# A change to a kernel

A Trainium2 kernel in Tile for eight cores. Each change is traced through the code before it is run; then its result is given, and at the end why.

## The inputs

From the reference program:

~~~python
D_MODEL = 1024
BATCH = 1
SEQ = 2048
DEPTH = 1
HEAD_DIM = 64
SWA_HEADS = 8
SWA_KV_HEADS = 2
SWA_GROUP = SWA_HEADS // SWA_KV_HEADS
WINDOW = 128
ATTN_BLOCK = 128
HG_HEADS = 4
HG_DK = 64
HG_DV = 64
HG_CHUNK = 16
MEM_LEN = 256
MEM_HEADS = 4
N_BUCKETS = 32
MAX_DISTANCE = 128
N_EXPERTS = 16
N_GROUPS = 4
EXPERTS_PER_GROUP = N_EXPERTS // N_GROUPS
TOP_K = 2
D_EXPERT = 512
MOE_BLOCK = 256
LN_EPS = 1e-5
RMS_EPS = 1e-6
ALPHA = (2 * DEPTH) ** 0.25
BETA = (8 * DEPTH) ** -0.25
SPLITS = (SWA_HEADS * HEAD_DIM, SWA_KV_HEADS * HEAD_DIM, SWA_KV_HEADS * HEAD_DIM,
          HG_HEADS * HG_DK, HG_HEADS * HG_DK, HG_HEADS * HG_DV, HG_HEADS * HG_DV,
          MEM_HEADS * HEAD_DIM)
IN_WIDTH = sum(SPLITS)
MIX_WIDTH = SWA_HEADS * HEAD_DIM + HG_HEADS * HG_DV + MEM_HEADS * HEAD_DIM
kernel_name = "hybrid_swa_hgrn2_memory_moe_deepnorm"
_drawn_inputs = setup_float32
def setup_float32(seed: int = 0) -> dict:
    key = jax.random.key(0)
    ks = jax.random.split(key, 20)
    def normal(k, shape, scale):
        return jax.random.normal(k, shape, jnp.float32) * scale
    col_scale = jnp.concatenate([jnp.full((wd,), s, jnp.float32) for wd, s in
                                 zip(SPLITS, (1.0, 1.0, BETA, 1.0, 1.0, BETA, 1.0, 1.0))])
    mem_scale = jnp.concatenate([jnp.ones((MEM_HEADS * HEAD_DIM,), jnp.float32),
                                 jnp.full((MEM_HEADS * HEAD_DIM,), BETA, jnp.float32)])
    return {
        "x": normal(ks[0], (BATCH, SEQ, D_MODEL), 1.0),
        "mem": normal(ks[1], (BATCH, MEM_LEN, D_MODEL), 1.0),
        "w_in": normal(ks[2], (DEPTH, D_MODEL, IN_WIDTH), D_MODEL ** -0.5) * col_scale,
        "b_in": normal(ks[3], (DEPTH, IN_WIDTH), 0.02),
        "w_mem_kv": normal(ks[4], (DEPTH, D_MODEL, 2 * MEM_HEADS * HEAD_DIM), D_MODEL ** -0.5) * mem_scale,
        "attn_sinks": normal(ks[5], (DEPTH, SWA_HEADS), 0.5),
        "rel_bias": normal(ks[6], (N_BUCKETS, SWA_HEADS), 0.5),
        "hgrn_lb_logits": normal(ks[7], (DEPTH, HG_HEADS * HG_DK), 1.0),
        "hgrn_norm": 1.0 + normal(ks[8], (DEPTH, HG_DV), 0.02),
        "w_out": normal(ks[9], (DEPTH, MIX_WIDTH, D_MODEL), MIX_WIDTH ** -0.5 * BETA),
        "ln1_g": 1.0 + normal(ks[10], (DEPTH, D_MODEL), 0.02),
        "ln1_b": normal(ks[11], (DEPTH, D_MODEL), 0.02),
        "w_router": normal(ks[12], (D_MODEL, N_EXPERTS), D_MODEL ** -0.5),
        "router_bias": normal(ks[13], (N_EXPERTS,), 0.01),
        "w_gate": normal(ks[14], (DEPTH, N_EXPERTS, D_MODEL, D_EXPERT), D_MODEL ** -0.5),
        "w_up": normal(ks[15], (DEPTH, N_EXPERTS, D_MODEL, D_EXPERT), D_MODEL ** -0.5),
        "w_down": normal(ks[16], (DEPTH, N_EXPERTS, D_EXPERT, D_MODEL), D_EXPERT ** -0.5 * BETA),
        "ln2_g": 1.0 + normal(ks[17], (DEPTH, D_MODEL), 0.02),
        "ln2_b": normal(ks[18], (DEPTH, D_MODEL), 0.02),
    }
def setup_float32(seed=0):
    import zlib
    import numpy as np
    out = dict(_drawn_inputs(seed))
    spreads = {}
    factors = {'attn_sinks': 8.0, 'hgrn_norm': 5.371, 'ln2_g': 2.879, 'ln2_b': 2.903}
    for name, (base, spread) in spreads.items():
        noise = np.random.default_rng([zlib.crc32(name.encode()), seed]).standard_normal(out[name].shape)
        drawn = base * np.exp(spread * noise) if base else spread * noise
        out[name] = __import__('jax').numpy.asarray(drawn.astype(out[name].dtype))
    for name, factor in factors.items():
        out[name] = (out[name] * factor).astype(out[name].dtype)
    return out
def setup_inputs():
    return {k: jnp.asarray(v).astype(jnp.bfloat16) for k, v in setup_float32(0).items()}
~~~

## The kernel

This version passes the check below. Parts that the changes do not touch are left out, as marked.

~~~python
import math
import ml_dtypes
import numpy as np
import concourse.bass as bass
from concourse import mybir
from concourse.replica_groups import get_cc_xor_peer_info
F32 = mybir.dt.float32
BF16 = mybir.dt.bfloat16
U8 = mybir.dt.uint8
AF = mybir.ActivationFunctionType
OP = mybir.AluOpType
AX = mybir.AxisListType
RG = [list(range(8))]
ALPHA = 2.0 ** 0.25
LN_EPS = 1e-5
RMS_EPS = 1e-6
NEG = -1.0e30
CAP = 32
SUB = CAP // 2
LEVELS = (128, 64, 32, 16)
MESH = ("core_a", "core_b", "hbm")
def input_shard_spec():
    return {
        "w_gate": (None, MESH, None, None),
        "w_up": (None, MESH, None, None),
        "w_down": (None, MESH, None, None),
    }
LATE = 27136
class _Bump:
    def __init__(self, pool, base):
        self.pool, self.cur, self.off = pool, base, {}
    def tile(self, shape, dtype, name, tag=None, bufs=1):
        key = tag or name
        if key not in self.off:
            n = int(np.prod(shape[1:])) * mybir.dt.size(dtype)
            self.off[key] = self.cur
            self.cur += bufs * (-(-n // 32) * 32)
        return self.pool.tile(shape, dtype, name=name, tag=key, bufs=bufs, offset=self.off[key])
def _bucket_onehot():
    d = np.arange(128)
    large = 16 + (np.log(np.maximum(d, 1).astype(np.float32) / np.float32(16)) / math.log(8.0) * 16).astype(np.int32)
    b = np.where(d < 16, d, np.minimum(large, 31))
    oh = np.zeros((32, 128), np.float32)
    oh[b, d] = 1.0
    return oh
def _level_masks():
    s = np.arange(128)[:, None]
    t = np.arange(128)[None, :]
    out = []
    for z in LEVELS:
        h = z // 2
        out.append((s // z == t // z) & (s % z < h) & (t % z >= h))
    out.append((s // 8 == t // 8) & (s <= t))
    return np.stack(out, 1).astype(np.uint8)
def _flags():
    f = np.zeros((8, 128, 16), np.float32)
    for c in range(8):
        f[c, :, 0:8] = (np.arange(8) < c)[None, :]
        f[c, :, 8] = NEG if c == 0 else -NEG
    return f
def kernel(tc, ins, outs):
# ... lines 62 to 64 left out
    def const(arr, name):
        return nc.inline_tensor(np.ascontiguousarray(arr), name=name)
# ... lines 67 to 80 left out
    f_dram = nc.dram_tensor("f_dram", [8, 16384], BF16)
    from contextlib import ExitStack
    ctx = ExitStack()
    with ctx:
        per = ctx.enter_context(tc.sbuf_pool(name="per", bufs=1))
        psum = ctx.enter_context(tc.psum_pool(name="psum", bufs=8))
        def ps(dt=F32):
            if dt == F32:
                return psum.tile([128, 512], F32, name="ps", tag="ps")
            return psum.tile([128, 1024], BF16, name="psb", tag="ps")
        ev = [0]
        def evac(out_ap, in_ap, scale=None):
            ev[0] += 1
            if ev[0] % 2:
                if scale is None:
                    nc.vector.tensor_copy(out_ap, in_ap)
                else:
                    nc.vector.tensor_scalar(out_ap, in_ap, float(scale), None, OP.mult)
            else:
                nc.scalar.activation(out_ap, in_ap, AF.Copy, scale=1.0 if scale is None else float(scale))
        mm = nc.tensor.matmul
        ident = per.tile([128, 128], BF16, name="ident")
        tri = per.tile([128, 128], BF16, name="tri")
        ones = per.tile([128, 384], BF16, name="ones")
        flags = per.tile([128, 16], F32, name="flags")
        xr = per.tile([128, 3, 1024], BF16, name="xr")
        w_out = per.tile([128, 8, 1024], BF16, name="w_out", tag="w_out")
        wg0 = per.tile([128, 8, 512], BF16, name="wg0", tag="wg0")
        wu0 = per.tile([128, 8, 512], BF16, name="wu0", tag="wu0")
        wd0 = per.tile([128, 4, 1024], BF16, name="wd0")
        lnp = per.tile([128, 4, 1024], BF16, name="lnp")
        wrb = per.tile([128, 8, 16], BF16, name="wrb")
        rb = per.tile([128, 16], BF16, name="rb")
        nhalf = per.tile([128, 8], F32, name="nhalf")
        iota = per.tile([128, CAP], BF16, name="iota")
        mix = per.tile([128, 2, 1024], BF16, name="mix")
        nc.scalar.preload_act_table_set("natural_log_exp_and_others")
        nc.vector.memset(ones[:], 1.0)
        nc.vector.memset(nhalf[:], -0.5)
        nc.gpsimd.iota(iota[:], [[1, CAP]], base=0, channel_multiplier=0, allow_small_or_imprecise_dtypes=True)
        x = ins["x"]
        ld = nc.sync.dma_start
        ld(out=ident[:], in_=c_ident[:, :])
        ld(out=xr[:, 1, :], in_=x[0, bass.ds(pid * 256, 128), :])
        ld(out=xr[:, 2, :], in_=x[0, bass.ds(pid * 256 + 128, 128), :])
        arena = ctx.enter_context(tc.sbuf_pool(name="arena", bufs=1))
        lt = _Bump(arena, 0)
        fr = _Bump(arena, LATE)
        bk = _Bump(arena, LATE)
        bx = _Bump(arena, 0)
        w_in = per.tile([128, 8, 2048], BF16, name="w_in", tag="w_in")
        bpad = fr.tile([128, 2048], BF16, name="bpad")
        nc.gpsimd.memset(bpad[:], 0.0)
        nc.gpsimd.dma_start(out=bpad[0:1, :], in_=ins["b_in"][0:1, :])
        w_in_d = ins["w_in"][0, :, :].rearrange("(k p) c -> p k c", p=128)
        def load_win(lo, hi):
            ld(out=w_in[:, :, lo:hi], in_=w_in_d[:, :, lo:hi])
        load_win(1024, 1280)
        oh = fr.tile([32, 128], BF16, name="oh")
        ld(out=oh[:], in_=c_oh[:, :])
        rel = fr.tile([32, 8], BF16, name="rel")
# ... lines 142 to 146 left out
        nw = fr.tile([128, 64], BF16, name="nw")
        ld(out=nw[:], in_=ins["hgrn_norm"][0:1, :].to_broadcast([128, 64]))
        load_win(512, 768)
        swap = fr.tile([128, 128], BF16, name="swap")
        ld(out=swap[:], in_=c_swap[:, :])
        load_win(0, 512)
        masks = fr.tile([128, 5, 128], U8, name="masks")
        ld(out=masks[:], in_=c_mask[:, :, :])
        sink = fr.tile([128, 8], BF16, name="sink")
        ld(out=sink[:], in_=ins["attn_sinks"][0:1, :].to_broadcast([128, 8]))
        load_win(1792, 2048)
        lnr = per.tile([128, 128], BF16, name="lnr")
# ... lines 159 to 162 left out
        wo_own = fr.tile([128, 1024], BF16, name="wo_own")
# ... lines 164 to 166 left out
        alid = per.tile([128, 2, 128], BF16, name="alid")
        ld(out=alid[:], in_=c_alid[:, :, :])
        memr = fr.tile([128, 2, 1024], BF16, name="memr")
        ld(out=memr[:], in_=ins["mem"][0, :, :].rearrange("(t p) d -> p t d", p=128))
        wmem = fr.tile([128, 8, 512], BF16, name="wmem")
        ld(out=wmem[:], in_=ins["w_mem_kv"][0, :, :].rearrange("(k p) c -> p k c", p=128))
        selt = lt.tile([128, 12, 128], BF16, name="selt")
        ld(out=selt[:], in_=c_sel[:, :, :])
        ql = fr.tile([128, 5, 4, 128], BF16, name="ql")
        kl = fr.tile([128, 5, 4, 128], BF16, name="kl")
        nc.gpsimd.memset(ql[:], 0.0)
        nc.gpsimd.memset(kl[:], 0.0)
        kTz = lt.tile([128, 2, 2, 384], BF16, name="kTz")
        nc.gpsimd.memset(kTz[:], 0.0)
        sbd = fr.tile([128, 4, 128], BF16, name="sbd")
        nc.gpsimd.memset(sbd[:], 0.0)
        sc = fr.tile([128, 2, 4, 128], BF16, name="sc")
        nc.gpsimd.memset(sc[:], 0.0)
        mkz = lt.tile([128, 4, 256], BF16, name="mkz")
        nc.gpsimd.memset(mkz[:], 0.0)
        nmb = fr.tile([128, 2, 128], BF16, name="nmb")
# ... lines 188 to 193 left out
        tb = fr.tile([128, 8, 128], BF16, name="tb")
# ... lines 195 to 206 left out
        circ = fr.tile([128, 8, 128], BF16, name="circ")
# ... lines 208 to 211 left out
        xT = per.tile([128, 8, 384], BF16, name="xT")
        for t in (1, 2, 0):
# ... lines 214 to 216 left out
            evac(xT[:, :, t * 128 : (t + 1) * 128], p[:].rearrange("p (k q) -> p k q", k=8))
        def proj_T(o_ap, lhs, lhs_b, lo, hi):
            mm(o_ap, lhsT=lhs_b, rhs=ones[:, 0 : hi - lo] if hi - lo <= 256 else None, start=True, stop=False)
            for k in range(8):
                mm(o_ap, lhsT=lhs(k), rhs=xT[:, k, lo:hi], start=False, stop=(k == 7))
        def proj_R(o_ap, t, lo, hi):
            mm(o_ap, lhsT=ones[:, 0:128], rhs=bpad[:, lo:hi], start=True, stop=False)
            for k in range(8):
                mm(o_ap, lhsT=xT[:, k, t * 128 : (t + 1) * 128], rhs=w_in[:, k, lo:hi], start=False, stop=(k == 7))
        pf = ps()
        for ct in range(2):
            c0 = 1024 + ct * 128
            proj_T(pf[:, ct * 256 : ct * 256 + 256], lambda k: w_in[:, k, c0 : c0 + 128], bpad[:, c0 : c0 + 128], 128, 384)
        fab = fr.tile([128, 512], F32, name="fab", tag="t2", bufs=3)
        lf = fr.tile([128, 512], F32, name="lf")
        lkk = fr.tile([128, 512], F32, name="lkk", tag="t2", bufs=3)
        nc.scalar.activation(fab[:], pf[:], AF.Abs)
        nc.scalar.activation(fab[:], fab[:], AF.Exp, scale=-1.0)
        nc.scalar.activation(fab[:], fab[:], AF.Ln, bias=1.0)
        nc.vector.scalar_tensor_tensor(lf[:], pf[:], 0.0, fab[:], OP.min, OP.subtract)
        nc.vector.tensor_tensor(lkk[:], lf[:], pf[:], OP.subtract)
        nc.vector.tensor_scalar(lf[:], lf[:], -20.0, None, OP.max)
        bcum = fr.tile([128, 4, 128], F32, name="bcum")
        onesf = fr.tile([128, 128], F32, name="onesf")
# ... lines 241 to 245 left out
        kb = fr.tile([128, 4, 128], F32, name="kb")
        nc.vector.tensor_tensor(kb[:], lkk[:].rearrange("p (u t) -> p u t", u=4), bcum[:], OP.subtract)
        pq = ps()
        for ct in range(2):
            c0 = 768 + ct * 128
            proj_T(pq[:, ct * 256 : ct * 256 + 256], lambda k: w_in[:, k, c0 : c0 + 128], bpad[:, c0 : c0 + 128], 128, 384)
        qth = fr.tile([128, 512], F32, name="qth", tag="t2", bufs=3)
        qq = fr.tile([128, 4, 128], F32, name="qq")
# ... lines 254 to 257 left out
        vh = fr.tile([128, 2, 256], BF16, name="vh")
        gs = fr.tile([128, 2, 256], F32, name="gs")
        gth = fr.tile([128, 2, 256], F32, name="gth", tag="t2", bufs=3)
# ... lines 261 to 272 left out
        qT = lt.tile([128, 4, 256], BF16, name="qT")
        vaug = lt.tile([128, 3, 2, 65], BF16, name="vaug")
# ... lines 275 to 296 left out
        gb = per.tile([128, 16], F32, name="gb")
        gbb = per.tile([128, 16], BF16, name="gbb")
# ... lines 299 to 302 left out
        wrf = per.tile([128, 8, 16], F32, name="wrf")
        wr2 = per.tile([128, 8, 32], BF16, name="wr2")
        wra = per.tile([128, 8, 32], BF16, name="wra")
        nc.gpsimd.tensor_tensor(wrf[:], wrb[:], gb[:, 0:8].unsqueeze(2).to_broadcast([128, 8, 16]), OP.mult)
        nc.gpsimd.tensor_copy(wr2[:, :, 0:16], wrf[:])
        nc.gpsimd.tensor_tensor(wr2[:, :, 16:32], wrf[:], wr2[:, :, 0:16], OP.subtract)
        nc.gpsimd.tensor_scalar(wrf[:], wrf[:], ALPHA, None, OP.mult)
        nc.gpsimd.tensor_copy(wra[:, :, 0:16], wrf[:])
        nc.gpsimd.tensor_tensor(wra[:, :, 16:32], wrf[:], wra[:, :, 0:16], OP.subtract)
        def qk_tmp():
            return (
                fr.tile([128, 512], F32, name="qe", tag="qe", bufs=2),
                fr.tile([128, 512], F32, name="ke", tag="ke", bufs=2),
            )
        for li, z in enumerate(LEVELS):
# ... lines 318 to 325 left out
            kev = ke[:, 0:256].rearrange("p (n z) -> p n z", z=h)
            nc.vector.tensor_tensor(qev, bv[:, :, h:z], ref, OP.subtract)
            nc.gpsimd.tensor_tensor(kev, kv[:, :, 0:h], ref, OP.add)
            nc.scalar.activation(qev, qev, AF.Exp)
# ... lines 330 to 337 left out
        ref = bv[:, :, 3:4].to_broadcast([128, 64, 8])
        nc.vector.tensor_tensor(qe[:].rearrange("p (n z) -> p n z", z=8), bv, ref, OP.subtract)
        nc.gpsimd.tensor_tensor(
            ke[:].rearrange("p (n z) -> p n z", z=8), kb[:].rearrange("p u (n z) -> p (u n) z", z=8), ref, OP.add
# ... lines 342 to 347 left out
        qb = fr.tile([128, 4, 128], BF16, name="qb")
# ... lines 349 to 351 left out
        kpe = fr.tile([128, 4, 128], F32, name="kpe", tag="t2", bufs=3)
        kp = fr.tile([128, 4, 128], BF16, name="kp")
        kpe_done = nc.gpsimd.tensor_tensor(kpe[:], kb[:], bcum[:, :, 127:128].to_broadcast([128, 4, 128]), OP.add)
        nc.scalar.activation(kp[:], kpe[:], AF.Exp)
        dd = fr.tile([128, 4], F32, name="dd")
# ... lines 357 to 360 left out
        kpt = fr.tile([128, 4, 128], BF16, name="kpt")
# ... lines 362 to 366 left out
        ud = fr.tile([128, 4, 64], F32, name="ud")
# ... lines 368 to 370 left out
        msg = fr.tile([128, 2, 65], F32, name="msg")
# ... lines 372 to 376 left out
        allmsg = fr.tile([128, 8, 2, 65], F32, name="allmsg")
        with tc.collective(replica_groups=RG, shared_outs=[allmsg[:]], sems=1) as cc:
            (r,) = cc.sems
            inc = cc.remote_dma_broadcast_einops(allmsg[:], msg[:], remote_sem=r, repeat="R p c f -> S p R c f")
            cc.wait_inc(r, inc, acquire=[allmsg[:]])
            sent = cc.last_trigger
        def ld(out, in_):
            i = nc.sync.dma_start(out=out, in_=in_)
            tc.add_manual_dep(
                i.ins, sent.ins.name, mybir.DependencyInfo(mybir.DependencyClass.Sync, mybir.DependencyReason.DATA), reason="after send"
            )
        def load_expert(e, g, u, d):
            ld(out=g, in_=ins["w_gate"][0, e].rearrange("(k p) c -> p k c", p=128))
            ld(out=u, in_=ins["w_up"][0, e].rearrange("(k p) c -> p k c", p=128))
            ld(out=d, in_=ins["w_down"][0, e].rearrange("(k p) c -> p k c", p=128))
        ld(out=w_out[:], in_=ins["w_out"][0, :, :].rearrange("(k p) c -> p k c", p=128))
        load_expert(0, wg0[:], wu0[:], wd0[:])
        for i, nm_ in enumerate(("ln1_g", "ln1_b", "ln2_g", "ln2_b")):
            ld(out=lnp[:, i, :], in_=ins[nm_][0:1, :].to_broadcast([128, 1024]))
        for li in range(5):
            for par in range(2):
# ... lines 398 to 414 left out
        biasc = lt.tile([128, 8, 128], BF16, name="biasc")
        biasp = lt.tile([128, 8, 128], BF16, name="biasp")
        biasp0 = fr.tile([128, 8, 128], BF16, name="biasp0")
        with tc.issue_after(kpe_done.ins):
            nc.gpsimd.affine_select(
                out=biasc[:], in_=circ[:], pattern=[[0, 8], [1, 128]], compare_op=OP.is_ge, fill=NEG, base=0,
# ... lines 421 to 425 left out
            )
        with tc.issue_after(msg_done.ins):
            nc.vector.tensor_scalar(biasp0[:], biasp[:], flags[:, 8:9], None, OP.min)
        mx = fr.tile([128, 2, 12], F32, name="mx")
        esk = lt.tile([128, 2, 8], F32, name="esk")
        nmT = lt.tile([128, 2, 128], BF16, name="nmT")
# ... lines 432 to 447 left out
        dm = fr.tile([128, 8, 2], F32, name="dm")
        fb = flags[:, 0:8].unsqueeze(2).to_broadcast([128, 8, 2])
        nc.vector.scalar_tensor_tensor(dm[:], allmsg[:, :, :, 64], -1.0, fb, OP.add, OP.mult)
        nc.vector.tensor_scalar(dm[:], dm[:], 1.0, None, OP.add)
        for ct in range(2):
# ... lines 453 to 455 left out
        sin = fr.tile([128, 2, 2, 64], F32, name="sin")
# ... lines 457 to 468 left out
        mqT = fr.tile([128, 2, 256], BF16, name="mqT")
# ... lines 470 to 474 left out
        memT = fr.tile([128, 8, 256], BF16, name="memT")
# ... lines 476 to 491 left out
        mva = lt.tile([128, 2, 4, 65], BF16, name="mva")
# ... lines 493 to 501 left out
        woT = fr.tile([128, 8, 128], BF16, name="woT", tag="t2", bufs=3)
# ... lines 503 to 506 left out
        brow = per.tile([128, 16], F32, name="brow")
        csum = per.tile([128, 16], F32, name="csum")
        w2own = fr.tile([128, 32], BF16, name="w2own")
        w2f = fr.tile([128, 3, 16], F32, name="w2f")
# ... lines 511 to 524 left out
        nc.gpsimd.tensor_copy(w2own[:, 0:16], w2f[:, 0, :])
        nc.gpsimd.tensor_tensor(w2own[:, 16:32], w2f[:, 0, :], w2own[:, 0:16], OP.subtract)
        w2all = per.tile([128, 8, 32], BF16, name="w2all")
        with tc.collective(replica_groups=RG, shared_outs=[w2all[:]], sems=1) as cc:
            (r,) = cc.sems
            inc = cc.remote_dma_broadcast_einops(w2all[:], w2own[:], remote_sem=r, repeat="R p f -> S p R f")
            cc.wait_inc(r, inc, acquire=[w2all[:]])
# ... lines 532 to 542 left out
        hsq = fr.tile([128, 2, 256], F32, name="hsq", tag="t2", bufs=3)
        hms = fr.tile([128, 2, 4], F32, name="hms")
        ho = fr.tile([128, 2, 256], F32, name="ho", tag="t2", bufs=3)
# ... lines 546 to 579 left out
        rec = lt.tile([128, 2, 12], F32, name="rec")
        pm = lt.tile([128, 2, 4, 256], BF16, name="pm")
        prs = {}
        def swa_probs(b, g):
            pr = lt.tile([128, 2, 4, 128], BF16, name="pr", tag="pr", bufs=3)
# ... lines 585 to 616 left out
        def mem_probs(ct):
            for kt in range(2):
                p = ps()
                for h2 in range(2):
                    h = ct * 2 + h2
                    o = p[:, h2 * 256 : h2 * 256 + 256]
                    mm(o, lhsT=mkz[:, h, kt * 128 : kt * 128 + 128], rhs=mqT[:, ct, :], start=True, stop=False)
                    mm(o, lhsT=selt[:, 8 + h, :], rhs=nmT[:].rearrange("p b q -> p (b q)"), start=False, stop=True)
                nc.scalar.activation(pm[:, kt, ct * 2 : ct * 2 + 2, :].rearrange("p h q -> p (h q)"), p[:], AF.Exp)
# ... lines 626 to 647 left out
        w2 = per.tile([128, 8, 2048], BF16, name="w2", tag="w_in")
        wg = [wg0[:], w2[:, :, 0:512]]
        wu = [wu0[:], w2[:, :, 512:1024]]
        wd = [wd0[:], w2[:, 0:4, 1024:2048]]
        load_expert(1, wg[1], wu[1], wd[1])
        mixT = bk.tile([128, 8, 256], BF16, name="mixT")
        st = bk.tile([128, 2, 2, 6], F32, name="st")
        ag = bk.tile([128, 2, 3], F32, name="ag")
        zb = bk.tile([128, 2, 1024], BF16, name="zb")
        lg = bk.tile([128, 2, 16], F32, name="lg")
        raw = bk.tile([128, 2, 2, 16], F32, name="raw")
        sg = bk.tile([128, 2, 16], F32, name="sg")
        se = bk.tile([128, 2, 16], F32, name="se")
        hi = bk.tile([128, 2, 4, 2], F32, name="hi")
        lo = bk.tile([128, 2, 4, 2], F32, name="lo")
        m1 = bk.tile([128, 2, 4], F32, name="m1")
        m2 = bk.tile([128, 2, 4], F32, name="m2")
        t1 = bk.tile([128, 2, 4], F32, name="t1")
        gm = bk.tile([128, 2], F32, name="gm")
        isb = bk.tile([128, 2, 4], F32, name="isb")
        mk = bk.tile([128, 2, 16], F32, name="mk")
        mkb = bk.tile([128, 2, 16], BF16, name="mkb")
        gw = bk.tile([128, 2, 16], F32, name="gw")
        gsum = bk.tile([128, 2], F32, name="gsum")
        pos = bk.tile([128, 2, 16], F32, name="pos")
        posb = bk.tile([128, 2, 16], BF16, name="posb")
        ohd = bk.tile([128, 2, 2, 8, CAP], BF16, name="ohd")
        ohw = bk.tile([128, 2, 2, 2, 8, SUB], BF16, name="ohw")
        recv = [bk.tile([128, 8, 2, 8, CAP], BF16, name=f"recv{b}") for b in range(2)]
        x1 = bk.tile([128, 1024], F32, name="x1")
        xh = bk.tile([128, 2, 2, 1024], BF16, name="xh")
        pn = [None, None]
        def ln_rstd(b):
            nc.vector.bn_aggr(ag[:, b, 0:2], st[:, b])
            nc.vector.tensor_scalar(ag[:, b, 1:2], ag[:, b, 1:2], LN_EPS, None, OP.add)
            nc.gpsimd.tensor_tensor(ag[:, b, 1:2], ag[:, b, 1:2], nhalf[:, 0:1], OP.pow)
        def mix_T(b):
            for c, e in ((0, nc.vector.tensor_copy), (1, nc.scalar.copy)):
                p = ps(BF16)
                for k in range(4):
                    kk = (k + 4 * (1 - c)) if b else k + 4 * c
                    nc.tensor.transpose(p[:, k * 128 : (k + 1) * 128], mix[:, b, kk * 128 : kk * 128 + 128], ident[:])
                k0 = 4 * (1 - c) if b else 4 * c
                e(mixT[:, k0 : k0 + 4, b * 128 : (b + 1) * 128], p[:, 0:512].rearrange("p (k q) -> p k q", k=4))
        def mix_residual(b):
            pn[b] = [ps(), ps()]
            for n in range(2):
                for h in range(2):
                    mm(pn[b][n][:], lhsT=alid[:, h, :], rhs=xr[:, 1 + b, n * 512 : n * 512 + 512], start=(h == 0), stop=False)
        def logits(b):
            pl = ps()
            for k in range(8):
                mm(pl[:, 0:32], lhsT=xT[:, k, 128 + b * 128 : 256 + b * 128], rhs=wra[:, k, :], start=(k == 0), stop=False)
            for k in range(8):
                mm(pl[:, 0:32], lhsT=mixT[:, k, b * 128 : b * 128 + 128], rhs=w2all[:, k, :], start=False, stop=(k == 7))
            nc.scalar.copy(raw[:, b], pl[:, 0:32].rearrange("p (h e) -> p h e", h=2))
            nc.vector.tensor_tensor(lg[:, b, :], raw[:, b, 0, :], raw[:, b, 1, :], OP.add)
        def out_proj(b, n):
            for k in range(8):
                mm(
                    pn[b][n][:], lhsT=mixT[:, k, b * 128 : b * 128 + 128], rhs=w_out[:, k, n * 512 : n * 512 + 512],
                    start=False, stop=(k == 7),
                )
            nc.vector.bn_stats(st[:, b, n, :], pn[b][n][:])
        def route(b):
            ln_rstd(b)
            nc.vector.tensor_scalar(ag[:, b, 0:1], ag[:, b, 0:1], -1.0, None, OP.mult)
            nc.vector.scalar_tensor_tensor(lg[:, b, :], csum[:], ag[:, b, 0:1], lg[:, b, :], OP.mult, OP.add)
            nc.vector.scalar_tensor_tensor(lg[:, b, :], lg[:, b, :], ag[:, b, 1:2], brow[:], OP.mult, OP.add)
            nc.scalar.activation(lg[:, b, :], lg[:, b, :], AF.Tanh, scale=0.5)
            nc.vector.tensor_scalar(sg[:, b], lg[:, b], 0.5, 0.5, OP.mult, OP.add)
            nc.vector.tensor_tensor(se[:, b], sg[:, b], rb[:], OP.add)
            s4 = se[:, b].rearrange("p (g i) -> p g i", i=4)
            nc.vector.tensor_tensor(hi[:, b], s4[:, :, 0:2], s4[:, :, 2:4], OP.max)
            nc.vector.tensor_tensor(lo[:, b], s4[:, :, 0:2], s4[:, :, 2:4], OP.min)
            nc.vector.tensor_tensor(m1[:, b], hi[:, b, :, 0], hi[:, b, :, 1], OP.max)
            nc.vector.tensor_tensor(t1[:, b], hi[:, b, :, 0], hi[:, b, :, 1], OP.min)
            nc.vector.tensor_tensor(m2[:, b], lo[:, b, :, 0], lo[:, b, :, 1], OP.max)
            nc.vector.tensor_tensor(m2[:, b], m2[:, b], t1[:, b], OP.max)
            nc.vector.tensor_tensor(t1[:, b], m1[:, b], m2[:, b], OP.add)
# ... lines 728 to 732 left out
        def normed(b):
            nc.vector.tensor_tensor(ag[:, b, 2:3], ag[:, b, 0:1], ag[:, b, 1:2], OP.mult)
            for n in range(2):
                nc.scalar.activation(
                    zb[:, b, n * 512 : n * 512 + 512], pn[b][n][:], AF.Identity, scale=ag[:, b, 1:2], bias=ag[:, b, 2:3]
                )
        def positions(b):
            p = ps()
            mm(p[:, 0:16], lhsT=tri[:], rhs=mkb[:, b, :], start=True, stop=True)
            nc.vector.scalar_tensor_tensor(pos[:, b], p[:, 0:16], 1.0, mkb[:, b, :], OP.add, OP.mult)
            nc.vector.tensor_scalar(posb[:, b], pos[:, b], -1.0, None, OP.add)
            for el in range(2):
                posv = posb[:, b, :].rearrange("p (s e) -> p e s", e=2)
                nc.vector.tensor_tensor(
                    ohd[:, b, el], iota[:].unsqueeze(1).to_broadcast([128, 8, CAP]),
                    posv[:, el].unsqueeze(2).to_broadcast([128, 8, CAP]), OP.is_equal,
                )
        def dispatch(b):
            send = bk.tile([128, 8, 2, 8, CAP], BF16, name=f"send{b}", tag="snd", bufs=2)
            for d in range(8):
# ... lines 753 to 760 left out
                else:
                    nc.vector.tensor_scalar(send[:, :, :, d], pv, gb[:, d : d + 1], gb[:, 8 + d : 9 + d], OP.mult, OP.add)
            with tc.collective(replica_groups=RG, shared_outs=[recv[b][:]], sems=1) as cc:
                (r,) = cc.sems
                inc = cc.remote_dma_broadcast_einops(
                    recv[b][:], send[:], remote_sem=r, rearrange="R p S e d c -> S p R e d c"
# ... lines 767 to 772 left out
            nc.vector.tensor_scalar(gw[:, b], gw[:, b], gsum[:, b : b + 1], None, OP.mult)
            with tc.issue_after(sent.ins):
                for el in range(2):
                    gwv = gw[:, b, :].rearrange("p (s e) -> p e s", e=2)
# ... lines 777 to 779 left out
                    )
                nc.gpsimd.tensor_tensor(x1[:], zb[:, b, :], lnp[:, 0, :], OP.mult)
                nc.gpsimd.tensor_tensor(x1[:], x1[:], lnp[:, 1, :], OP.add)
                nc.gpsimd.tensor_scalar(x1[:], x1[:], ALPHA, None, OP.mult)
                nc.gpsimd.tensor_copy(xh[:, b, 0, :], x1[:])
                nc.gpsimd.tensor_tensor(xh[:, b, 1, :], x1[:], xh[:, b, 0, :], OP.subtract)
        mix_T(0)
        mix_residual(0)
# ... lines 788 to 790 left out
        logits(0)
        with tc.high_priority():
            route(0)
        last = swa_probs(1, 1)
        swa_out(1, 0)
        mem_out(1)
        mix_residual(1)
        with tc.issue_after(last.ins):
            normed(0)
        positions(0)
        swa_out(1, 1)
        mix_T(1)
        dispatch(0)
        out_proj(1, 0)
        out_proj(1, 1)
        logits(1)
        route(1)
        normed(1)
        cmx = bk.tile([128, 1], F32, name="cmx")
        call = bk.tile([128, 8, 1], F32, name="call")
        cmi = bk.tile([128, 1], mybir.dt.int32, name="cmi")
        def count_slots():
            p = ps()
            mm(p[:, 0:32], lhsT=ones[:, 0:128], rhs=mkb[:].rearrange("p b e -> p (b e)"), start=True, stop=True)
            nc.vector.tensor_reduce(cmx[:], p[:, 0:32], AX.X, OP.max)
            with tc.collective(replica_groups=RG, shared_outs=[call[:]], sems=1) as cc:
                (r,) = cc.sems
                inc = cc.remote_dma_broadcast_einops(call[:], cmx[:], remote_sem=r, repeat="R p c -> S p R c")
                cc.wait_inc(r, inc, acquire=[call[:]])
        def fullest():
            nc.vector.tensor_reduce(cmi[:], call[:].rearrange("p r c -> p (r c)"), AX.X, OP.max)
            return nc.values_load(cmi[0:1, 0:1], min_val=0, max_val=128)
        comb = bk.tile([128, 2, 2, 2, 128], BF16, name="comb")
        hT = [bk.tile([128, 4, 2, 2, 8, SUB], BF16, name=f"hT{el}") for el in range(2)]
        sil = bk.tile([128, 2, 256], F32, name="sil")
        yrecv = [[bx.tile([128, 2, 1024], BF16, name=f"yrecv{b}{el}") for el in range(2)] for b in range(2)]
        nsil = [0]
        def up(el, b, ms):
            for m in ms:
                pg = ps()
                pp = ps()
                for p, wt in ((pg, wg[el]), (pp, wu[el])):
                    for k in range(8):
                        mm(
                            p[:, 0:256], lhsT=wt[:, k, m * 128 : m * 128 + 128], rhs=recv[b][:, :, el, k, :],
                            start=(k == 0), stop=(k == 7),
                        )
                sl = sil[:, nsil[0] % 2]
                nsil[0] += 1
                nc.scalar.activation(sl, pg[:, 0:256], AF.Silu)
                nc.vector.tensor_tensor(
                    hT[el][:, m, b].rearrange("p q s a -> p s q a"),
                    sl.rearrange("p (s q a) -> p s q a", s=8, a=SUB),
                    pp[:, 0:256].rearrange("p (s q a) -> p s q a", s=8, a=SUB), OP.mult
                )
        def comb_T(b):
            p = ps(BF16)
            for el in range(2):
                for hf in range(2):
                    i = el * 2 + hf
                    nc.tensor.transpose(p[:, i * 128 : (i + 1) * 128], ohw[:, b, el, hf].rearrange("p s a -> p (s a)"), ident[:])
            evac(comb[:, b].rearrange("p e q t -> p (e q t)"), p[:, 0:512])
        def down(el, b):
            ysend = bk.tile([128, 2, 1024], BF16, name=f"ys{el}{b}", tag="ys", bufs=2)
            for hf in range(2):
                for n in range(2):
                    p = ps()
                    for m in range(4):
                        mm(
                            p[:], lhsT=hT[el][:, m, b, hf].rearrange("p s a -> p (s a)"),
                            rhs=wd[el][:, m, n * 512 : n * 512 + 512], start=(m == 0), stop=(m == 3),
                        )
                    evac(ysend[:, hf, n * 512 : n * 512 + 512], p[:])
            yr = yrecv[b][el]
            with tc.collective(replica_groups=RG, shared_outs=[yr[:]], sems=1) as cc:
                (r,) = cc.sems
                inc = cc.remote_dma_broadcast_einops(yr[:], ysend[:], remote_sem=r, rearrange="R (S a) b c -> S (R a) b c")
                cc.wait_inc(r, inc, acquire=[yr[:]])
        def residual(b, first=False, last=False):
            for n in range(2):
                for h in range(2):
                    mm(
                        pn[b][n][:], lhsT=ident[:], rhs=xh[:, b, h, n * 512 : n * 512 + 512], start=(first and h == 0),
                        stop=(last and h == 1),
                    )
        def combine(b, el, first=False, last=False):
            for n in range(2):
                for hf in range(2):
                    mm(
                        pn[b][n][:], lhsT=comb[:, b, el, hf, :], rhs=yrecv[b][el][:, hf, n * 512 : n * 512 + 512],
                        start=(first and hf == 0), stop=(last and hf == 1),
                    )
        ob = bx.tile([128, 2, 1024], BF16, name="ob")
        fin = [
            per.tile([128, 8, 1024], BF16, name="fin0", tag="w_out"),
            per.tile([128, 8, 512], BF16, name="fin1", tag="wg0"),
            per.tile([128, 8, 512], BF16, name="fin2", tag="wu0"),
        ]
        fpc = [fin[0][:, :, 0:512], fin[0][:, :, 512:1024], fin[1][:], fin[2][:]]
        def finish(b):
            so = [fin[0][:]] if b == 0 else [fin[1][:], fin[2][:]]
            with tc.collective(replica_groups=RG, shared_outs=so, sems=2, stream=f"out{b}") as cc:
                for n in range(2):
                    nc.vector.bn_stats(st[:, b, n, :], pn[b][n][:])
                ln_rstd(b)
                nc.vector.tensor_scalar(ag[:, b, 0:1], ag[:, b, 0:1], -1.0, None, OP.mult)
                for n in range(2):
                    lo = n * 512
                    rt = bx.tile([128, 512], F32, name="res", tag="res", bufs=2)
                    t = rt[:]
                    nc.vector.scalar_tensor_tensor(t, pn[b][n][:], ag[:, b, 0:1], lnp[:, 2, lo : lo + 512], OP.add, OP.mult)
                    nc.vector.scalar_tensor_tensor(
                        ob[:, b, lo : lo + 512], t, ag[:, b, 1:2], lnp[:, 3, lo : lo + 512], OP.mult, OP.add
                    )
                    f = fpc[b * 2 + n]
                    r = cc.sems[n]
                    ov = out[0, :, :].rearrange("(r t p) c -> t p r c", p=128, t=2)[b][:, :, lo : lo + 512]
                    for arm in tc.SwitchCoreId([mybir.EngineType.Pool, mybir.EngineType.SP], n=128):
                        rank = arm.logical % 8
                        if rank:
                            to = get_cc_xor_peer_info(arm.logical, rank)
                            cc.remote_dma(
                                f[:, rank, :], ob[:, b, lo : lo + 512], remote_sem=r, pid=to.peer_pid,
                                routing_id=to.peer_routing_id, dma_engine_mask=to.peer_dma_mask,
                            )
                        else:
                            if n == 0:
                                cc.wait_entry_barrier(synchronizes=so)
                            inc = 0
                            for rr in range(1, 8):
                                inc += bin(get_cc_xor_peer_info(arm.logical + rr, rr).peer_dma_mask).count("1")
                            cc.wait_inc(r, inc, acquire=[f])
                            nc.sync.dma_start(out=ov[:, 0, :], in_=ob[:, b, lo : lo + 512])
                            nc.sync.dma_start(out=ov[:, 1:8, :], in_=f[:, 1:8, :])
        def spill(count):
            fb = _Bump(arena, bk.off["snd"])
            fx = _Bump(arena, bk.off["x1"])
            fm = _Bump(arena, bk.off["mixT"])
            with tc.If(count > CAP):
                with tc.For_i(0, 3, 1):
                    nc.vector.tensor_scalar(posb[:], posb[:], -float(CAP), None, OP.add)
                    for b in range(2):
                        for el in range(2):
                            foh = fb.tile([128, 8, CAP], BF16, name="foh")
                            fow = fb.tile([128, 2, 8, SUB], BF16, name="fow")
                            fsend = fb.tile([128, 8, 8, CAP], BF16, name="fsend")
                            frecv = fb.tile([128, 8, 8, CAP], BF16, name="frecv")
                            fh = fb.tile([128, 4, 2, 8, SUB], BF16, name="fh")
                            fsil = fb.tile([128, 256], F32, name="fsil")
                            fys = fb.tile([128, 2, 1024], BF16, name="fys")
                            fyr = fm.tile([128, 2, 1024], BF16, name="fyr")
                            fct = fx.tile([128, 2, 128], BF16, name="fct")
                            ftm = fx.tile([128, 512], F32, name="ftm")
                            pv = posb[:, b, :].rearrange("p (s e) -> p e s", e=2)[:, el]
                            gv = gw[:, b, :].rearrange("p (s e) -> p e s", e=2)[:, el]
                            nc.vector.tensor_tensor(
                                foh[:], iota[:].unsqueeze(1).to_broadcast([128, 8, CAP]),
                                pv.unsqueeze(2).to_broadcast([128, 8, CAP]), OP.is_equal,
                            )
                            nc.vector.tensor_tensor(
                                fow[:].rearrange("p q s a -> p s q a"), foh[:].rearrange("p s (q a) -> p s q a", q=2),
                                gv.unsqueeze(2).unsqueeze(3).to_broadcast([128, 8, 2, SUB]), OP.mult,
                            )
                            for d in range(8):
                                p = ps()
                                mm(
                                    p[:, 0:256], lhsT=zb[:, b, d * 128 : d * 128 + 128], rhs=foh[:].rearrange("p s c -> p (s c)"),
                                    start=True, stop=True,
                                )
                                nc.vector.tensor_scalar(
                                    fsend[:, :, d], p[:, 0:256].rearrange("p (s c) -> p s c", s=8), gb[:, d : d + 1],
                                    gb[:, 8 + d : 9 + d], OP.mult, OP.add,
                                )
                            with tc.collective(replica_groups=RG, shared_outs=[frecv[:]], sems=1) as cc:
                                (r,) = cc.sems
                                inc = cc.remote_dma_broadcast_einops(
                                    frecv[:], fsend[:], remote_sem=r, rearrange="R p S d c -> S p R d c"
                                )
                                cc.wait_inc(r, inc, acquire=[frecv[:]])
                            for m in range(4):
                                pg = ps()
                                pp = ps()
                                for p, wt in ((pg, wg[el]), (pp, wu[el])):
                                    for k in range(8):
                                        mm(
                                            p[:, 0:256], lhsT=wt[:, k, m * 128 : m * 128 + 128], rhs=frecv[:, :, k, :],
                                            start=(k == 0), stop=(k == 7),
                                        )
                                nc.scalar.activation(fsil[:], pg[:, 0:256], AF.Silu)
                                nc.vector.tensor_tensor(
                                    fh[:, m].rearrange("p q s a -> p s q a"), fsil[:].rearrange("p (s q a) -> p s q a", s=8, a=SUB),
                                    pp[:, 0:256].rearrange("p (s q a) -> p s q a", s=8, a=SUB), OP.mult,
                                )
                            for hf in range(2):
                                for n in range(2):
                                    p = ps()
                                    for m in range(4):
                                        mm(
                                            p[:], lhsT=fh[:, m, hf].rearrange("p s a -> p (s a)"),
                                            rhs=wd[el][:, m, n * 512 : n * 512 + 512], start=(m == 0), stop=(m == 3),
                                        )
                                    nc.vector.tensor_copy(fys[:, hf, n * 512 : n * 512 + 512], p[:])
                            with tc.collective(replica_groups=RG, shared_outs=[fyr[:]], sems=1) as cc:
                                (r,) = cc.sems
                                inc = cc.remote_dma_broadcast_einops(fyr[:], fys[:], remote_sem=r, rearrange="R (S a) b c -> S (R a) b c")
                                cc.wait_inc(r, inc, acquire=[fyr[:]])
                            p = ps(BF16)
                            for hf in range(2):
                                nc.tensor.transpose(p[:, hf * 128 : hf * 128 + 128], fow[:, hf].rearrange("p s a -> p (s a)"), ident[:])
                            nc.vector.tensor_copy(fct[:].rearrange("p q t -> p (q t)"), p[:, 0:256])
                            for n in range(2):
                                p = ps()
                                for hf in range(2):
                                    mm(
                                        p[:], lhsT=fct[:, hf, :], rhs=fyr[:, hf, n * 512 : n * 512 + 512],
                                        start=(hf == 0), stop=(hf == 1),
                                    )
                                xv = xh[:, b, :, n * 512 : n * 512 + 512]
                                nc.vector.tensor_tensor(ftm[:], p[:], xv[:, 0], OP.add)
                                nc.vector.tensor_tensor(ftm[:], ftm[:], xv[:, 1], OP.add)
                                nc.vector.tensor_copy(xv[:, 0], ftm[:])
                                nc.vector.tensor_tensor(xv[:, 1], ftm[:], xv[:, 0], OP.subtract)
        up(0, 0, range(4))
        positions(1)
        count_slots()
        up(1, 0, range(2))
        dispatch(1)
        up(1, 0, range(2, 4))
        comb_T(0)
        down(0, 0)
        down(1, 0)
        up(0, 1, range(4))
        spill(fullest())
        pn[0] = [ps(), ps()]
        combine(0, 0, first=True)
        combine(0, 1)
        residual(0, last=True)
        finish(0)
        up(1, 1, range(4))
        comb_T(1)
        down(0, 1)
        down(1, 1)
        pn[1] = [ps(), ps()]
        residual(1, first=True)
        combine(1, 0)
        combine(1, 1, last=True)
        front_order.__exit__(None, None, None)
        finish(1)
~~~

## The check

Each version is built for the chip and then run in the instruction-level simulator with its race detector on. The run must end, and the outputs must be finite and agree with the reference within bounds. A version can fail by a data race, a semaphore race, a deadlock, NaN or inf, wrong values, a read of memory that it has not written, or a refusal by the build. The simulator fills memory that was never written with NaN and refuses most reads of bytes that still belong to an earlier tile. Tile gives a tile its slot at its first write; tiles of one tag take their slots in the order in which the code first writes them, while other ready work may be reordered; a deadlock over slots is found when the kernel is built. The race detector takes semaphore waits and drains, with what follows from them, as order. Queue order serves between TensorE's matmuls and transposes, except in the row-tile case below; on another engine it does not order a compute instruction's write after an earlier compute instruction's read, whatever the distance. It also counts as data races, when nothing orders them, two engines on one PSUM bank and 32-partition quadrant, reads included; two matmuls from different row tiles of one tiling mode into one bank and quadrant; and two Pool instructions in which different Q7 cores both read or both write the same 16 partitions, the cores being counted from each operand's start partition. A wait on an engine's compute instruction covers its earlier compute instructions. Most reads of SBUF or PSUM bytes last written under another tensor's name are refused, padding included.

## Change 1, to the kernel above

~~~diff
--- before.py
+++ after.py
@@ -881,24 +881,25 @@
                         start=(first and hf == 0), stop=(last and hf == 1),
                     )
         ob = bx.tile([128, 2, 1024], BF16, name="ob")
+        fz = _Bump(arena, bk.off["snd"])
         fin = [
             per.tile([128, 8, 1024], BF16, name="fin0", tag="w_out"),
-            per.tile([128, 8, 512], BF16, name="fin1", tag="wg0"),
-            per.tile([128, 8, 512], BF16, name="fin2", tag="wu0"),
+            fz.tile([128, 8, 512], BF16, name="fin1"),
+            fz.tile([128, 8, 512], BF16, name="fin2"),
         ]
         fpc = [fin[0][:, :, 0:512], fin[0][:, :, 512:1024], fin[1][:], fin[2][:]]
-        def finish(b):
+        def finish(b, src, stream):
             so = [fin[0][:]] if b == 0 else [fin[1][:], fin[2][:]]
-            with tc.collective(replica_groups=RG, shared_outs=so, sems=2, stream=f"out{b}") as cc:
+            with tc.collective(replica_groups=RG, shared_outs=so, sems=2, stream=stream) as cc:
                 for n in range(2):
-                    nc.vector.bn_stats(st[:, b, n, :], pn[b][n][:])
+                    nc.vector.bn_stats(st[:, b, n, :], src[n])
                 ln_rstd(b)
                 nc.vector.tensor_scalar(ag[:, b, 0:1], ag[:, b, 0:1], -1.0, None, OP.mult)
                 for n in range(2):
                     lo = n * 512
                     rt = bx.tile([128, 512], F32, name="res", tag="res", bufs=2)
                     t = rt[:]
-                    nc.vector.scalar_tensor_tensor(t, pn[b][n][:], ag[:, b, 0:1], lnp[:, 2, lo : lo + 512], OP.add, OP.mult)
+                    nc.vector.scalar_tensor_tensor(t, src[n], ag[:, b, 0:1], lnp[:, 2, lo : lo + 512], OP.add, OP.mult)
                     nc.vector.scalar_tensor_tensor(
                         ob[:, b, lo : lo + 512], t, ag[:, b, 1:2], lnp[:, 3, lo : lo + 512], OP.mult, OP.add
                     )
@@ -923,10 +924,14 @@
                             nc.sync.dma_start(out=ov[:, 0, :], in_=ob[:, b, lo : lo + 512])
                             nc.sync.dma_start(out=ov[:, 1:8, :], in_=f[:, 1:8, :])
         def spill(count):
-            fb = _Bump(arena, bk.off["snd"])
-            fx = _Bump(arena, bk.off["x1"])
-            fm = _Bump(arena, bk.off["mixT"])
+            fb = _Bump(arena, bk.off["recv0"])
+            fa = _Bump(arena, bk.off["hT0"])
+            fm = _Bump(arena, bk.off["ys"])
             with tc.If(count > CAP):
+                acc = fa.tile([128, 2, 1024], F32, name="acc")
+                for b in range(2):
+                    for n in range(2):
+                        nc.vector.tensor_copy(acc[:, b, n * 512 : n * 512 + 512], pn[b][n][:])
                 with tc.For_i(0, 3, 1):
                     nc.vector.tensor_scalar(posb[:], posb[:], -float(CAP), None, OP.add)
                     for b in range(2):
@@ -937,10 +942,9 @@
                             frecv = fb.tile([128, 8, 8, CAP], BF16, name="frecv")
                             fh = fb.tile([128, 4, 2, 8, SUB], BF16, name="fh")
                             fsil = fb.tile([128, 256], F32, name="fsil")
-                            fys = fb.tile([128, 2, 1024], BF16, name="fys")
+                            fys = fm.tile([128, 2, 1024], BF16, name="fys")
                             fyr = fm.tile([128, 2, 1024], BF16, name="fyr")
-                            fct = fx.tile([128, 2, 128], BF16, name="fct")
-                            ftm = fx.tile([128, 512], F32, name="ftm")
+                            fct = fb.tile([128, 2, 128], BF16, name="fct")
                             pv = posb[:, b, :].rearrange("p (s e) -> p e s", e=2)[:, el]
                             gv = gw[:, b, :].rearrange("p (s e) -> p e s", e=2)[:, el]
                             nc.vector.tensor_tensor(
@@ -1005,11 +1009,10 @@
                                         p[:], lhsT=fct[:, hf, :], rhs=fyr[:, hf, n * 512 : n * 512 + 512],
                                         start=(hf == 0), stop=(hf == 1),
                                     )
-                                xv = xh[:, b, :, n * 512 : n * 512 + 512]
-                                nc.vector.tensor_tensor(ftm[:], p[:], xv[:, 0], OP.add)
-                                nc.vector.tensor_tensor(ftm[:], ftm[:], xv[:, 1], OP.add)
-                                nc.vector.tensor_copy(xv[:, 0], ftm[:])
-                                nc.vector.tensor_tensor(xv[:, 1], ftm[:], xv[:, 0], OP.subtract)
+                                av = acc[:, b, n * 512 : n * 512 + 512]
+                                nc.vector.tensor_tensor(av, p[:], av, OP.add)
+                for b in range(2):
+                    finish(b, [acc[:, b, n * 512 : n * 512 + 512] for n in range(2)], f"spill{b}")
         up(0, 0, range(4))
         positions(1)
         count_slots()
@@ -1020,12 +1023,11 @@
         down(0, 0)
         down(1, 0)
         up(0, 1, range(4))
-        spill(fullest())
         pn[0] = [ps(), ps()]
         combine(0, 0, first=True)
         combine(0, 1)
         residual(0, last=True)
-        finish(0)
+        finish(0, [t[:] for t in pn[0]], "out0")
         up(1, 1, range(4))
         comb_T(1)
         down(0, 1)
@@ -1035,4 +1037,5 @@
         combine(1, 0)
         combine(1, 1, last=True)
         front_order.__exit__(None, None, None)
-        finish(1)
+        finish(1, [t[:] for t in pn[1]], "out1")
+        spill(fullest())
~~~

### Trace

1. Hunks in order.
 - `fin1` and `fin2` leave `per` tags `wg0`/`wu0` for `fz`, an arena bump at `bk.off["snd"]`.
 - `finish` takes `src` and `stream` in place of `pn[b]` and `out{b}`.
 - `spill` bases move: `fb` to `recv0`, `fa` (new) to `hT0`, `fm` to `ys`. A new `acc` is filled from the four `pn` banks.
 - `fys` moves to `fm`, `fct` to `fb`, and `ftm` goes away.
 - The per-round sum goes into `acc` instead of `xh`; two more `finish` calls stand inside the `If`, with streams `spill0` and `spill1`.
 - `spill(fullest())` moves from before `combine(0, ...)` to the end, after `finish(1)`.

2. Do the offset keys exist when they are read? `fz` reads `bk.off["snd"]` after `dispatch(0)` has been called, so `send0` has set it. `spill` reads `recv0`, `hT0` and `ys` at its call at the very end, after all four `down` calls. All keys exist.

3. Does `fz` fit? `send` is 8*2*8*32*2 = 8192 bytes, with `bufs=2`, so `snd` spans 16384. `fin1` is 8*512*2 = 8192 and `fin2` the same: `fin1` lies on the first slot and `fin2` on the second. The next key, `cmx`, starts at snd+16384, so `cmx`, and `call` and `cmi`, needed later by `fullest`, are not touched.

4. Can a peer write `fin1` while this core still sends `send0` or `send1`? The writes come in `finish(1)`, through `cc.remote_dma(f[:, rank, :], ...)`, with `shared_outs=so` and `cc.wait_entry_barrier(synchronizes=so)`. The same `shared_outs=so` guarded `fin1` over the live `wg0`. Moreover `finish(1)` depends on `pn[1]`, which needs `yrecv[1][el]`, and those rows come from all cores' expert work on the block-1 dispatch. A peer that returned its rows had received its part of this core's `send1` in full. Part of `dispatch` is left out, but `recv[b][:], send[:]` is printed. The bytes are dead by then.

5. Does anyone read `fin1` bytes not written under its name? The read is `f[:, 1:8, :]`; ranks 1 to 7 are the slots written. Slot 0 is neither written nor read. The own block goes out from `ob`.

6. `wg0` and `wu0` are now kept to the end, which the late spill needs: `wg[0]` is `wg0[:]`. `wg[1]`, `wu[1]`, `wd[1]` are in `w2`, tag `w_in`, with no later user of that tag printed. `wd0` has no tag partner. `fin0` still takes `w_out`, whose last read is `out_proj(1, 1)`. The weights are intact for the spill.

7. Spill space from `recv0`: `foh` 512, `fow` 512, `fsend` 4096, `frecv` 4096, `fh` 2048, `fsil` 1024, `fct` 512, together 12800. `recv0` and `recv1` are 8192 each, 16384, so `x1` and `xh` behind them stay untouched. `recv[1]` is last read in `up(1, 1, ...)`, before.
 `acc` is 2*1024*4 = 8192; `hT0` and `hT1` are 4*2*2*8*16*2 = 4096 each: exact, and `sil` behind is spared. The last `hT` read is `down(1, 1)`.
 `fys` and `fyr` are 4096 each on the two `ys` slots of 4096. The arena does not grow.

8. Are the live inputs of the spill clear of these ranges? It reads `zb`, `posb`, `gw`, `iota`, `gb`, `ident`, weights, `st`, `ag`, `lnp`. `zb`, `gw`, `posb`, `st`, `ag` precede `recv0` in `bk`. None is overlapped. `finish` rewrites `ag`, but `zb` was made from it long before and the loop does not read `ag`.

9. PSUM. `pn[0]` now lives from `combine(0, 0)` to the copies in the `If`, two of eight banks. `up(1, 1)` takes `pg` and `pp` per trip, with six banks left. `comb_T` takes one, each `down` four in sequence. Then `pn[1]` takes two more, leaving four. Inside the spill, one group needs at most `pg` and `pp` at once. Would a fixed ring stall on the held slots? Slots come from a free pool, and `pn[0]`/`pn[1]` were already held by `mix_residual` while other `ps` tiles passed. With four banks free, no cycle forms.
 `finish(0)` reading its banks on VectorE touches only `pn[0]`'s banks; matmuls go to others, so no collision in the sense of the Trainium skill's PSUM page, which speaks of bank and quadrant.

10. Accumulation groups. `combine(0, 0, first=True)` starts and `residual(0, last=True)` ends; block 1 starts with `residual(1, first=True)` and ends with `combine(1, 1, last=True)`. All stops precede both `finish` and the copy. Nothing matmuls into `pn` afterwards, so `acc` gets the full sum.

11. Values in the spill. Before, each round was folded into `xh`, and `combine` plus `residual` added it. Now `acc` starts as residual plus first 32 slots, and each round adds `fct.T @ fyr`. Trips: `posb` shifted by 32, 64, 96 covers slots 32 to 127. Same sum, kept in fp32. `fow` carries `gv`, as before. The layer norm is then redone from `acc`. If `count <= CAP`, the first outputs stand, and they are complete because no slot exceeds 31. `call` holds the maximum of all cores, so all cores branch alike.

12. Operands. `nc.vector.tensor_tensor(av, p[:], av, OP.add)` has one PSUM input, in line with the Trainium skill's one-tensor-from-PSUM rule for VectorE. The in-place output has the same access pattern as its input. `bn_stats` and `scalar_tensor_tensor` on `acc` read fp32 SBUF, starting at partition 0 like `lnp`. The copies are fp32 PSUM to SBUF. All legal.

13. Two writes of `out`. Could the second `finish` overtake the first output DMA? The Trainium skill says DMAs on one queue are not ordered, only the completion semaphore serves. Block half from `ob`: the second `scalar_tensor_tensor` writes `ob[:, b, ...]`, so it must wait for the DMA that reads `ob`; that wait is on its full completion, which includes the `out` write. Rows from `f`: the second `finish` names the tiles of `f` again in `shared_outs=so`, which orders the new writes to `f` after the old `f` read, the same DMA that wrote `out`. Each second DMA thus follows completion of the first.

14. Semaphores. Each added collective passes `sems=2` and a new stream name, `spill0`, `spill1`. The code holds about a dozen collectives, below the 256 semaphores on the core, of which some are reserved. Whether the builder limits streams, or `SwitchCoreId` inside an `If`, is not shown; collectives within an `If` and a `For_i` already stood in the code, and the new `finish` calls are outside the loop.

15. Order at the end. `front_order.__exit__` runs before `finish(1)`, and `spill` follows it; its opening is left out, so nothing is concluded from it. `cmi` is written and loaded by `fullest` from `call`, acquired in `count_slots`. Nothing in the `If` is awaited by earlier work, so no wait cycle arises.

16. Weighing. The sizes match the dead tiles, the weights stay live, the sum is equal and both rewrites of `out` are ordered. The riskiest access is the remote write into `fin1` over `send0`; `shared_outs=so` and the `yrecv` dependence close it. What remains open is unseen builder behaviour for two more streamed collectives in the `If`. The forecast is a pass.

Verdict before the run: it passes the check (chance of passing: 72 in 100).

### Result

The version deadlocked.

~~~text
concourse.bass_interp.DeadlockException: Deadlock detected!
Tile ps_2634 (needed by I-2610, BassTileLoopBlock from kernel.py::935) is waiting for a slot of tag 'ps' (without tag= or offset=, a tile's tag is its name) of pool 'psum' (bufs=8); only 4 of that tag's slots are held (by ps_1710, ps_1711, ps_2221, ps_2222), but this control-flow block can't start until as many are free as its body uses.
If the tiles on a line above must be live at the same time, raise bufs= for their tag or give some of them another tag.
Core 0, ins I-3260, InstRemoteDMABroadcastHostgenTriggerAnt from kernel.py::893 deadlocked waiting for instruction I-2766, InstRemoteDMABroadcastHostgenTriggerAnt from kernel.py::997 to start in instruction I-3260
Core 0, ins I-3260, InstRemoteDMABroadcastHostgenTriggerAnt from kernel.py::893 deadlocked waiting for instruction I-2817, InstRemoteDMABroadcastHostgenTriggerAnt from kernel.py::968 to start in instruction I-3260
Core 0, ins I-3262, InstBNStats from kernel.py::895 deadlocked waiting for instruction I-2936, InstTensorTensor from kernel.py::1013 to complete in instruction I-3262
Core 0, ins I-3263, InstBNStats from kernel.py::895 deadlocked waiting for instruction I-2940, InstTensorTensor from kernel.py::1013 to complete in instruction I-3263
Core 0, ins I-3264, InstBNStatsAggregate from kernel.py::681 deadlocked waiting for instruction I-3262, InstBNStats from kernel.py::895 to complete in instruction I-3264
Core 0, ins I-3264, InstBNStatsAggregate from kernel.py::681 deadlocked waiting for instruction I-3263, InstBNStats from kernel.py::895 to complete in instruction I-3264
Core 0, ins I-3265, InstTensorScalarPtr from kernel.py::682 deadlocked waiting for instruction I-3264, InstBNStatsAggregate from kernel.py::681 to complete in instruction I-3265
Core 0, ins I-3266, InstTensorTensor from kernel.py::683 deadlocked waiting for instruction I-3265, InstTensorScalarPtr from kernel.py::682 to complete in instruction I-3266
[cut]
~~~

## Trying a fix

The message says that the loop block of line 935, `tc.For_i(0, 3, 1)`, cannot start: `ps_1710`, `ps_1711`, `ps_2221` and `ps_2222` hold four of the eight `ps` slots, and the body wants more than the remaining four. The four holders match `pn[0]` and `pn[1]`, two banks each. Change 1 made their last reads the copies into `acc` inside `tc.If(count > CAP)`. An `If` is scheduled as one unit, so tiles from outside evidently stay held through it, although the copies stand before the loop. The printed waits on the spill's collectives and on its sums, such as I-2936, follow from that; the rest is cut. One repair is to end the last use of all four banks before the `If`. Copying into `acc` ahead of it does so and keeps the late spill whole.

~~~diff
--- before.py
+++ after.py
@@ -928,9 +928,9 @@
             fa = _Bump(arena, bk.off["hT0"])
             fm = _Bump(arena, bk.off["ys"])
+            acc = fa.tile([128, 2, 1024], F32, name="acc")
+            for b in range(2):
+                for n in range(2):
+                    nc.vector.tensor_copy(acc[:, b, n * 512 : n * 512 + 512], pn[b][n][:])
             with tc.If(count > CAP):
-                acc = fa.tile([128, 2, 1024], F32, name="acc")
-                for b in range(2):
-                    for n in range(2):
-                        nc.vector.tensor_copy(acc[:, b, n * 512 : n * 512 + 512], pn[b][n][:])
                 with tc.For_i(0, 3, 1):
                     nc.vector.tensor_scalar(posb[:], posb[:], -float(CAP), None, OP.add)
~~~

All readers of `pn` now stand outside the `If`, so all eight `ps` slots can be free when it starts, as in the passing kernel. `acc` still covers exactly the 8192 dead bytes of `hT0` and `hT1`, and its copies wait for the last `down`. The sum is unchanged. The risk is a fault hidden so far: `finish` with its core switch inside the `If`, or the second writes of `fin0` to `fin2` and `out`. A pass is more likely than not. Chance of passing: 69 in 100.

The patched version passed the check.

The run confirms that four banks whose last readers stand before the `If` no longer block the loop; it does not show how the builder counts a body's use, and the patched version was not run on a chip. The patch cures the fault for the check. It gives up the condition on four copies, which now also run when `count <= CAP`. Nothing printed shows whether `count` exceeded `CAP` in the check, so the pass need not have exercised the spill's second writes.

## Why change 1 failed

The rule that decides the case is in the message: a control-flow block cannot start until as many slots are free as its body uses. The printed body takes 23 `ps` tiles per `(b, el)` (8+8+4+1+2), 92 in all. The message does not say how use is counted. Before the change `spill(fullest())` ran ahead of `pn[0] = [ps(), ps()]`, and the `mix_residual` tiles had their last printed read in `normed`, so no `pn` tile was held at the loop.

On a chip. The build stops while the instructions are being ordered, so no program exists and nothing reaches a chip.

The trace in hindsight. Step 9 went wrong. It says "one group needs at most `pg` and `pp` at once" and "With four banks free, no cycle forms". It treated the loop as straight-line code that takes slots one by one. It let `pn[0]` live "to the copies in the `If`" and did not ask whether the slots come free there, before the loop in the same `If`. Its precedent, `mix_residual` tiles held while others passed, was outside any control-flow block.

Step 15, "no wait cycle arises", falls with it: it looked only for earlier work that awaits the `If`. Step 16 inherits the error: it leaves open only the streamed collectives, not the slots. The patched version keeps both of those in the `If`, and it passed.

Step 14's "about a dozen collectives" is a miscount: the printed code has 11 outside `spill`, 8 in the unrolled loop body and 2 new, which make 21, and their `sems=` add up to 25. The conclusion on 256 stands.

To carry over. When a control-flow block takes tiles of a tag of which outer tiles are live, count the slots free at the block's start against its body's use, and check whether the outer tiles' last uses lie before the outermost enclosing block or inside it.
